# A change to a kernel

A Trainium2 kernel in raw Bass. Each change is traced through the code before it is run; then its result is given, and at the end why.

## The inputs

From the reference program:

~~~python
D_MODEL = 2048
BATCH = 1
SEQ = 256
DEPTH = 1
GRID_W = 64
CTX_LEN = 256
EPS = 1e-6
CONV_DIM = D_MODEL // 2
CONV_WIDTH = 31
SGU_DIM = D_MODEL // 2
SGU_CHUNK = 128
SGU_GROUPS = SGU_DIM // 128
NA_HEAD_DIM = 64
NA_HEADS = (D_MODEL // 2) // NA_HEAD_DIM
NA_DIM = NA_HEADS * NA_HEAD_DIM
NA_KH = 8
NA_KW = 16
N_BRANCH = 3
D_FF = 4 * D_MODEL
Q_OFF = 2 * CONV_DIM + 2 * SGU_DIM
K_OFF = Q_OFF + NA_DIM
V_OFF = K_OFF + NA_DIM
G_OFF = V_OFF + NA_DIM
IN_DIM = G_OFF + N_BRANCH * D_MODEL
NEG_INF = -1e30
DEPTH_2 = 2
CHUNK = 64
N_META = 16
Q_BLOCK = 128
N_MIXERS = 2
RMS_EPS = 1e-6
DA_HEADS = 8
DA_HEAD_DIM = D_MODEL // (2 * DA_HEADS)
DA_V_DIM = 2 * DA_HEAD_DIM
ROPE_THETA = 500000.0
ROPE_DIM = DA_HEAD_DIM // 4
POOL_WINDOWS = (2, 4, 8, 16)
POOL_GROUPS = len(POOL_WINDOWS)
POOL_GROUP_DIM = D_MODEL // POOL_GROUPS
N_ATTN_LAYERS = (DEPTH_2 + 1) // 2
N_POOL_LAYERS = DEPTH_2 // 2
_drawn_inputs = setup_inputs
def setup_inputs(seed=0):
    out = dict(first_inputs(seed))
    for name, value in second_inputs(seed + 1).items():
        if name != "x":
            out[name + "_2"] = value
    return out
def setup_inputs(seed=0):
    import zlib
    import numpy as np
    out = dict(_drawn_inputs(seed))
    spreads = {}
    factors = {'norm1_g': 2.981,
     'b_in': 7.701,
     'conv_b': 27.21,
     'conv_ln_g': 14.56,
     'conv_ln_b': 64.0,
     'sgu_ln_g': 6.454,
     'sgu_ln_b': 25.197,
     'sgu_b': 3.323,
     'na_rpb': 6.906,
     'b_o': 27.452,
     'b_ff1': 19.225,
     'b_ff2': 26.368,
     'attn_lambda_q1_2': 8.0,
     'norm2_g': 3.82}
    for name, (base, spread) in spreads.items():
        noise = np.random.default_rng([zlib.crc32(name.encode()), seed]).standard_normal(out[name].shape)
        drawn = base * np.exp(spread * noise) if base else spread * noise
        out[name] = jnp.asarray(drawn.astype(out[name].dtype))
    for name, factor in factors.items():
        out[name] = (out[name] * factor).astype(out[name].dtype)
    return out
~~~

## The kernel

This version passes the check below. Parts that the changes do not touch are left out, as marked.

~~~python
from contextlib import ExitStack
import numpy as np
import concourse.bass as bass
from concourse import mybir
F32 = mybir.dt.float32
F32R = mybir.dt.float32r
ALU = mybir.AluOpType
ACT = mybir.ActivationFunctionType
AX = mybir.AxisListType
D = 2048
T = 256
NM = 16
L = T + NM
LP = 288
KU = 8
NRAW = 4
NSPLIT = 5
AHEAD = 3
MOD0 = (0, 4, 1, 5, 2, 6, 3, 7)
WHOLE = (2, 5)
NEARLY, NLEAD = 48, 4
NSTART = 64 + NLEAD
# ... lines 23 to 29 stand in the diff
VECS = [("c", 16), ("cc", 16), ("b_mod", 96), ("n1g", 16), ("n2g", 16), ("b_in", 104), ("conv_b", 8),
        ("cln_g", 8), ("cln_b", 8), ("conv_w", 248), ("sln_g", 8), ("sln_b", 8), ("b_o", 16),
        ("b_ff1", 64), ("b_ff2", 16), ("fin_g", 16), ("pre_g", 32), ("post_g", 32), ("sub_g", 2),
        ("p_scale", 16), ("lam", 4)]
VOFF = {}
_at = 0
for _n, _w in VECS:
    VOFF[_n] = _at
    _at += _w
NVEC = _at
C_ID, C_MASK, C_COS, C_SIN, C_ONE, C_EPS = 0, 128, 192, 192 + L, 192 + 2 * L, 193 + 2 * L
NCONST = 194 + 2 * L
SC, HB, BQ, G1, G1C, G2M, LAMC, SG, PB, FP = 0, 32, 136, 144, 160, 176, 192, 196, 200, 216
SQ = dict(sgv=0, cv=8, n2=16, s=32, on=64, z=80, pin=96, z2=112)
ADD = dict(sgv_m=0, sgv=8, cv_m=16, cv=24, n2=32, s=48, on=80, z=96, pin=111, z2=127)
MEAN = dict(x=0, ctx=1, sgv_m=2, sgv=3, cv_m=4, cv=5, n2=6, s1=7, s2=8, on=9, z=17, pin=18, z2=19)
CHUNKS = {L: (0, 128, L - 128), T: (NM, L - 128)}
MCOL = 288
LAST = (5, 10, 14, 16)
ROW = dict(x=0, ctx=1, sgv_m=2, sgv=3, cv_m=4, cv=5, s1=6, on=7, z=15, z2=16)
SGU_TICKS, PIN_TICKS = 7, 6
def conv_steps(t):
    return t % 2 if 26 <= t < 42 + SGU_TICKS else 2 + t % 2
CONV_TICKS, _n = 0, 0
while _n < 248:
    _n += conv_steps(CONV_TICKS)
    CONV_TICKS += 1
GATES = (72, 88, 56)
class Count:
    def __init__(self, sem):
        self.sem, self.n = sem, 0
    def up(self):
        self.n += 1
        return self.sem, 1
class Bank:
    def __init__(self, ap):
        self.ap, self.free = ap, None
class Ticks:
    def __init__(self):
        self.active = []
    def spawn(self, task):
        self.active.append(task)
        return task
    def tick(self):
        for task in list(self.active):
            if next(task, Ticks) is Ticks:
                self.active.remove(task)
    def finish(self, *tasks):
        for task in tasks:
            while task in self.active:
                self.tick()
def unit_plan():
    plan = []
    def full(name, m, kh=2):
        for h in range(kh):
            plan.append((name, m, h))
    def lead(name, m, h0=0):
        for h in range(2):
            for j in range(4):
                plan.append((name, m + j, h0 + h))
    mod = [("mod", nb, q) for nb in MODS for q in range(8)]
    mod0 = [("mod0" if q in WHOLE else "mods", nb, q) for nb in MOD0 for q in range(8)]
    plan += mod0[:NEARLY]
    for j in range(NLEAD):
        plan.append(("w_in", 40 + j, 0))
        plan += mod0[NEARLY + 8 * j:NEARLY + 8 * j + 8]
    for j in range(NLEAD):
        plan.append(("w_in", 40 + j, 1))
    for m in list(range(40 + NLEAD, 56)) + list(range(32, 40)) + list(range(24, 32)):
        full("w_in", m)
    for m in range(8):
        full("w_in", m)
        full("w_in", 8 + m)
    for m in range(16, 24):
        full("w_in", m)
    for g0, name in ((72, "w_sgu"), (88, "w_na"), (56, "w_conv")):
        for m in range(16):
            full("w_in", g0 + m)
            full(name, m, 1)
    for m in range(16):
        full("w_o", m)
    for c in range(4):
        if c == 0:
            lead("w_ff1", 0)
        for m in range(4 if c == 0 else 0, 16):
            full("w_ff1", 16 * c + m)
        lead("w_ff2", 0, 2 * c)
        for m in range(4, 16):
            plan.append(("w_ff2", m, 2 * c))
            plan.append(("w_ff2", m, 2 * c + 1))
    kv, q, glu, sgu, ff1 = NSTART, *(plan.index(("w_in", m, 0)) for m in (32, 0, 56)), plan.index(("w_ff1", 0, 0))
    out = []
# ... lines 122 to 128 stand in the diff
    assert out.index(("mod", 15, 7)) < out.index(("w_o", 14, 0))
    plan = out
    for h in range(8):
        for m in (16 + 2 * h, 17 + 2 * h, 2 * h, 2 * h + 1, 32 + 2 * h, 33 + 2 * h, 48 + 2 * h, 49 + 2 * h):
            full("w_ain", m)
    lead("w_aout", 0)
    for m in range(4, 16):
        full("w_aout", m)
    lead("w_pin", 0)
    for m in range(4, 32):
        full("w_pin", m)
    for g in range(4):
        plan += [("w_grp", g, 0), ("w_grp", g, 1)]
    lead("w_pout", 0)
    for m in range(4, 16):
        full("w_pout", m)
    return plan
def early_times(plan, lead):
    places = [i for i in range(NSTART) if plan[i][0] != "mod0"]
    at, n = [], 0
    for i in range(NSTART):
        seen = sum(p <= i for p in places)
        upto = min(len(places), seen + lead)
        at.append(places[n:upto])
        n = max(n, upto)
    return at
def split_times(plan):
    act, dve, later = {FIRST - 1: []}, {FIRST - 1: []}, []
    place, use, done = NSTART, NSTART, set()
    n = sum(name != "mod" for name, _, _ in plan[NSTART:])
    def ahead(j, limit):
        nonlocal place
        while place < len(plan) and place <= limit:
            if plan[place][0] != "mod":
                act[j].append(place)
            later.append(place)
            place += 1
    ahead(FIRST - 1, use + AHEAD)
    dve[FIRST - 1] += later[:AHEAD - 1]
    done.update(later[:AHEAD - 1])
    del later[:AHEAD - 1]
    for j in range(FIRST, FIRST + n):
        act[j], dve[j] = [], []
        while plan[use][0] == "mod":
            use += 1
        near = sum(plan[i][0] == "mod" for i in range(use, min(use + AHEAD + 3, len(plan))))
        dve[j] += later
        later.clear()
        ahead(j, use + AHEAD + min(near, 2))
        done.update(dve[j])
        while use not in done:
            dve[j].append(later[0])
            done.add(later.pop(0))
        use += 1
    return act, dve
def build(nc, ar, out_d):
    ctx = ExitStack()
    with ctx:
        def sem(name):
            return ctx.enter_context(nc.semaphore(name))
        def sb(name, shape, dt=F32, stack=ctx, side="left"):
            return stack.enter_context(nc.sbuf_tensor(name, shape, dt, side=side))
        vec = sb("vec", [128, NVEC])
        cst = sb("cst", [128, NCONST])
        modv = sb("modv", [128, 128])
        vt = sb("vt", [128, 256])
        H = sb("H", [128, 16, L])
        sb("front", [128, 8])
        msum = sb("msum", [128, 120], F32, ctx, "right")
        over = ExitStack()
        extra, under, upon = [], [], []
        for i in range(2):
            under.append(sb(f"under{i}", [128, 12, T], F32, over))
            extra.append(sb(f"raw{NRAW + i}", [128, KU * 128], F32, over))
            sb(f"beside{i}", [128, 16 * (LP - T)], F32, over)
        over.close()
        AH, AL = sb("AH", [128, 16, LP], F32R), sb("AL", [128, 16, LP], F32R)
        pad = sb("pad", [128, 16])
        rt, spare = pad[:, 0:4], pad[:, 4:5]
        raws = [sb(f"raw{i}", [128, KU * 128]) for i in range(NRAW)]
# ... lines 209 to 212 left out
        sb("after", [128, 128])
# ... lines 214 to 341 left out
        raw_at, load_no, before, loads, last = [], [], [], [0] * (NRAW + NEXTRA), {}
# ... lines 343 to 365 left out
        def mod_ends(j):
            return [plan[i][1] for i in dve_at.get(j, ()) if plan[i][0] == "mod" and plan[i][2] == 7]
# ... lines 368 to 390 left out
            unit = FIRST - 1
            def units(n):
                nonlocal unit
                for _ in range(n):
                    unit += 1
                    for _ in dve_at[unit]:
                        block_in()
            e.dma_start(vec[:, :], ar["vec"]).then_inc(s_vec, 16)
            for _ in range(3):
                block_in()
            e.dma_start(cst[:, :], ar["cst"]).then_inc(s_cst, 16)
            block_in()
            e.dma_start(H[:, :, NM:L], ar["x"]).then_inc(s_x, 16)
            for _ in range(4):
                block_in()
            e.dma_start(ctxv, ar["ctx"]).then_inc(s_ctx, 16)
            for _ in range(NSTART + NRAW + len(dve_at[FIRST - 1]) - 8):
                block_in()
            units(32 - NLEAD)
            e.dma_start(H[:, :, 0:NM], ar["meta"]).then_inc(s_meta, 16)
            e.wait_ge(s_vtok, 8)
            for h in range(2):
                bias_in(h)
            for n in range(38):
                units(1)
                u = n - 3
                if 0 <= u < 32 and u % 2 and 1 <= u // 2 < 15:
                    h = u // 2 + 1
                    e.wait_ge(s_bias, 2 * (h - 2) + 2)
                    bias_in(h)
            units(26)
            e.wait_ge(s_na, 16)
            e.dma_start(WS, ar["sgu_w"]).then_inc(s_ws, 16)
            e.dma_start(BSr, ar["sgu_b"].partition_broadcast(128)).then_inc(s_bs, 16)
            units(len(place_of) - unit - 1)
            for n, (k0, k1) in enumerate(zip((0, *LAST), LAST)):
                e.wait_ge(s_fin, n + 1)
                e.dma_start(out_d[:, k0:k1, :], Z[:, k0:k1, 0:T]).then_inc(s_out, 16)
            e.wait_ge(s_out, 16 * len(LAST))
        @block.tensor
        def _(e):
            ticks = Ticks()
            spawn, tick, finish = ticks.spawn, ticks.tick, ticks.finish
            bank = [Bank(p) for p in acc]
            s0, s1, tb, xb = Bank(S0), Bank(S1), Bank(TB), Bank(XB)
            unit_at, tile_at = -1, 0
            def opened(b):
                if b.free is not None:
                    e.wait_ge(*b.free)
                return b
            def unit(b, k0, parts, start, stop, ready=None):
                nonlocal unit_at
                unit_at += 1
                j = unit_at
                for nb in mod_ends(j):
                    spawn(mod_turn(nb))
                hi, lo = his[j % NSPLIT], los[j % NSPLIT]
                e.wait_ge(s_hi, j + 1)
                for k in range(KU):
                    if ready is not None:
                        ready(k0 + k)
                    many = len(parts(0)) > 1
                    for i, (xh, xl, o) in enumerate(parts(k0 + k)):
                        e.matmul(b.ap[:, o], hi[:, k, :], xh, start=start and k + i == 0, stop=False,
                                 skip_group_check=many)
                        e.matmul(b.ap[:, o], hi[:, k, :], xl, start=False, stop=False, skip_group_check=many)
                        if k + i == 0:
                            e.wait_ge(s_lo, j + 1)
                        mm = e.matmul(b.ap[:, o], los[j % NSPLIT][:, k, :], xh, start=False,
                                      stop=stop and k == KU - 1, skip_group_check=many)
                mm.then_inc(s_unit, 1)
                tick()
            def gemm(parts, free, n=2, ready=None):
                nonlocal tile_at
                b = opened(bank[tile_at % 4])
                tile_at += 1
                for i in range(n):
                    unit(b, KU * i, parts, i == 0, i == n - 1, ready)
                b.free = free
            def units_together(bs, k0, parts, start, stop, ready):
                nonlocal unit_at
                j0 = unit_at + 1
                unit_at += len(bs)
                for k in range(KU):
                    ready(k0 + k)
                    (xh, xl, o), = parts(k0 + k)
                    for i, b in enumerate(bs):
                        hi, lo = his[(j0 + i) % NSPLIT], los[(j0 + i) % NSPLIT]
                        if k == 0:
                            e.wait_ge(s_hi, j0 + i + 1)
                        e.matmul(b.ap[:, o], hi[:, k, :], xh, start=start and k == 0, stop=False)
                        e.matmul(b.ap[:, o], hi[:, k, :], xl, start=False, stop=False)
                        if k == 0:
                            e.wait_ge(s_lo, j0 + i + 1)
                        mm = e.matmul(b.ap[:, o], lo[:, k, :], xh, start=False, stop=stop and k == KU - 1)
                        if k == KU - 1:
                            mm.then_inc(s_unit, 1)
                for _ in bs:
                    tick()
            def gemm_lead(parts, frees, ready, out=None, joint=(0, 0)):
                nonlocal tile_at
                bs = [bank[(tile_at + i) % 4] for i in range(4)]
                tile_at += 4
                for i in range(2):
                    if joint[i]:
                        if i == 0:
                            for b in bs[:joint[i]]:
                                opened(b)
                        units_together(bs[:joint[i]], KU * i, parts, i == 0, i == 1, ready)
                    for m, b in enumerate(bs):
                        if m >= joint[i]:
                            if i == 0:
                                opened(b)
                            unit(b, KU * i, parts, i == 0, i == 1, ready)
                        if i == 1:
                            b.free = frees(m)
                            if out is not None:
                                spawn(out(m))
            def mean(key, n, total=ssum, last=None):
                opened(xb)
                e.wait_ge(s_add, last)
                e.matmul(XB[:, 0:n], ones[:, :], sumv(total, n), start=True, stop=True).then_inc(s_mean, 1)
                xb.free = (s_root, MEAN[key] + 1) if key != "s2" else (s_l1, 1)
            def turned_mean(key, n, last, i):
                opened(xb)
                e.wait_ge(s_add, last)
                for c, t in enumerate(CHUNKS[n]):
                    e.matmul(XB[:, MCOL + c:MCOL + c + 1], ssum[:, t:t + 128], ones[:, 0:1], start=(c == 0),
                             stop=False, skip_group_check=True)
                e.wait_ge(s_sq, i + 1)
                for c, t in enumerate(CHUNKS[n]):
                    t -= L - n
                    mm = e.matmul(XB[:, MCOL + c:MCOL + c + 1], sqr[i % 2][:, max(t, 0):max(t, 0) + 128],
                                  ones[:, 0:1], start=False, stop=True, skip_group_check=True)
                mm.then_inc(s_mean, 1)
            def turned_back(n, times, free):
                e.wait_ge(s_rt, times)
                c1 = 0
                for c, t in enumerate(CHUNKS[n]):
                    c0, c1 = c1, t + 128 - (L - n)
                    mm = e.matmul(XB[:, c0:c1], rt[:, c:c + 1].broadcast_to([128, 128]),
                                  ident[:, 128 - (c1 - c0):128], start=True, stop=True)
                mm.then_inc(s_rb, 1)
                xb.free = free
            e.wait_ge(s_setup, 1)
            e.matmul(XB[:, 0:2], ones[:, :], vt[:, LAMC:LAMC + 2], start=True, stop=True).then_inc(s_lamp, 1)
            xb.free = (s_lame, 1)
            lat = lambda k: [(A1H[:, k, :], A1L[:, k, :], slice(0, T))]
            both = lambda k: [(A1H[:, k, :], A1L[:, k, :], slice(0, T)), (CH[:, k, :], CL[:, k, :], slice(T, 2 * T))]
            def norms():
                for c, key in enumerate(("x", "ctx")):
                    for _ in range(6 - 3 * c):
                        yield
                    opened(xb)
                    for k in range(16):
                        if k % 4 == 0:
                            e.wait_ge(s_sqx, 4 * c + k // 4 + 1)
                        mm = e.matmul(XB[:, 0:T], ones[:, :], squares[4 * c + k // 4][:, k % 4, :],
                                      start=(k == 0), stop=(k == 15))
                    mm.then_inc(s_mean, 1)
                    xb.free = (s_root, MEAN[key] + 1)
                    yield
            def mod0_turn(r):
                yield
                if r < 7:
                    yield
# ... lines 557 to 568 left out
            for i in range(NSTART):
                name, nb, q = plan[i]
                if name == "w_in":
                    b = opened(bank[nb - 40])
# ... lines 573 to 575 left out
                r = MOD0.index(nb)
# ... lines 577 to 587 left out
                else:
                    unit_at += 1
                    u = unit_at
# ... lines 591 to 604 left out
            def mod_turn(nb):
                yield
                opened(xb)
                n = MODS.index(nb) + 1
                e.wait_ge(s_mod, 8 * n)
                for j in range(4):
                    mm = e.transpose(XB[:, 128 * j:128 * j + 128], macc[n % 2][:, 128 * j:128 * j + 128], ident)
                mm.then_inc(s_modt, 1)
                xb.free = (s_modv, n)
                yield
# ... lines 615 to 751 left out
            for c in range(4):
                if c == 0:
                    gemm_lead(shifted, lambda m: (s_fr, m + 1), h_ready)
                    for m in range(4, RAWS):
                        gemm(shifted, (s_fr, m + 1))
                for m in range(RAWS if c == 0 else 0, 16):
                    gemm(normal, (s_fr, 16 * c + m + 1),
                         ready=(lambda k: e.wait_ge(s_nl, k + 1)) if c == 0 and m == RAWS else None)
# ... lines 760 to 866 left out
            for g in range(4):
                for mp in range(2):
                    unit_at += 1
                    j = unit_at
# ... lines 871 to 894 left out
        def _(e):
# ... lines 896 to 898 left out
            unit_at, n_sq, n_root = FIRST - 1, 0, 0
# ... lines 900 to 909 left out
            def units(n, more=0):
                nonlocal unit_at
                for _ in range(n):
                    unit_at += 1
                    first_parts(unit_at)
# ... lines 915 to 954 left out
            def mod0_out(r, nb):
                if r < 7:
                    yield
                e.wait_ge(s_unit, unit_no["mods", nb, 7] + 1)
# ... lines 959 to 963 left out
                have.add(nb)
# ... lines 965 to 980 left out
            for i in range(NSTART):
                name, nb, q = plan[i]
                for p in act_early[i]:
                    first_part(p)
                if name != "w_in" and q == 7:
                    spawn(mod0_out(MOD0.index(nb), nb))
# ... lines 987 to 1130 left out
                e.wait_ge(s_vnt, m + 1)
                if m == 0:
                    e.wait_ge(s_na, 16)
                if m > 3:
                    e.wait_ge(s_sp, m - 3)
                e.activation(VQ[m % 4], TB[:, 0:T].rearrange("p (c q) -> p c q", c=2), ACT.Copy).then_inc(s_vq, 1)
                yield from gelu(8 + m, used["w_in", 16 + m, 0], m, col("b_in", 16 + m))
                yield
                e.wait_ge(s_sx, m + 1)
                e.activation(BH[:, m, :], tmp[3 + (8 + m) % 3][:, 0:T], ACT.Copy, scale=0.5).then_inc(s_bh, 1)
                yield
            for m in range(8):
                units(2)
                spawn(sgu_out(m))
            for _ in range(SGU_TICKS):
                tick()
            def gate_out(n, m):
                i = 16 * n + m
                e.wait_ge(s_unit, used["w_in", GATES[n] + m, 0])
                if i > 2:
                    e.wait_ge(s_br, i - 2)
                b = HB + GATES[n] + m
                e.activation(tg[i % 3][:, :], acc[2 * i % 4][:, 0:T], ACT.Tanh, scale=0.5,
                             bias=vt[:, b:b + 1]).then_inc(s_gate, 1)
                yield
            def mixed_out(m):
                yield
                e.wait_ge(s_mix, m + 1)
                if m == 0:
                    e.wait_ge(s_bl, 24)
                e.activation(Y1H[:, m, :], tmp[m % 3][:, 0:T], ACT.Copy, scale=0.5).then_inc(s_yh, 1)
                yield
            for n in range(3):
                if n == 1:
                    e.wait_ge(s_unit, used["w_sgu", 15, 0])
                    e.wait_ge(s_na, 16)
                    for k in range(8):
                        e.activation(BH[:, k, :], NA[:, k, :], ACT.Copy).then_inc(s_bh, 1)
                if n == 2:
                    finish(cv)
                    e.wait_ge(s_unit, used["w_na", 15, 0])
                    for k in range(8):
                        e.wait_ge(s_cy, k + 1)
                        e.activation(BH[:, k, :], CV[:, k, :], ACT.Copy, scale=0.5).then_inc(s_bh, 1)
                for m in range(16):
                    units(2)
                    spawn(gate_out(n, m))
                    units(1)
                    if n == 2:
                        spawn(mixed_out(m))
            for _ in range(3):
                tick()
            def wo_out(m):
                e.wait_ge(s_unit, used["w_o", m, 0])
                if m > 2:
                    e.wait_ge(s_h, m - 2)
                elif m == 0:
                    e.wait_ge(s_yl, 16)
                e.activation(tmp[m % 3][:, 0:T], acc[m % 4][:, 0:T], ACT.Identity, bias=col("b_o", m)).then_inc(s_wo, 1)
                yield
                e.wait_ge(s_h, m + 1)
                if m == 0:
                    e.wait_ge(s_sh, 1)
                    e.wait_ge(s_unit, used["w_conv", 15, 0])
                e.activation(AH[:, m, 0:T], H[:, m, NM:L], ACT.Identity, scale=vt[:, G2M + m:G2M + m + 1])
                square(H[:, m, NM:L], T)
                yield
                yield
            for m in range(16):
                units(2)
                spawn(wo_out(m))
            shift = modv[:, 48:64].unsqueeze(2).broadcast_to([128, 16, 2])
            e.wait_ge(s_modv, 12)
            e.activation(AH[:, :, T:T + 2], shift, ACT.Copy).then_inc(s_shl, 1)
            def n2():
                yield
                yield
                root(rown, T)
                yield
                for k in range(16):
# ... lines 1211 to 1217 stand in the diff
                i = 16 * c + m
                x = tmp[3 + i % 3]
                while n_root < MEAN["n2"] + 1:
                    yield
                yield
                e.wait_ge(s_fr, i + 1)
                e.activation(x[:, 0:T], x[:, 0:T], ACT.Square).then_inc(*own.up())
                e.wait_ge(own.sem, own.n)
                if m == 0:
                    e.wait_ge(s_unit, used["w_ff2", 15, c - 1] if c else used["w_o", 15, 0])
                e.activation(Y1H[:, m, :], x[:, 0:T], ACT.Copy).then_inc(s_fh, 1)
                yield
            def ff2_out(m):
                x = tmp[m % 3]
                e.wait_ge(s_unit, used["w_ff2", m, 3])
                if m > 2:
                    e.wait_ge(s_h, 16 + m - 2)
                e.activation(x[:, 0:T], acc[m % 4][:, 0:T], ACT.Identity, bias=col("b_ff2", m)).then_inc(s_fx, 1)
                yield
                yield
                e.wait_ge(s_h, 16 + m + 1)
                if m == 0:
                    e.wait_ge(s_unit, used["w_ff1", 63, 0])
                    e.wait_ge(s_setup, 3)
                e.activation(AH[:, m, NM:L], H[:, m, NM:L], ACT.Identity, scale=vt[:, FP + m:FP + m + 1])
                square(H[:, m, NM:L], T)
                square(H[:, m, NM:L], T, col("fin_g", m))
                yield
            def meta_tokens():
                mv, qv = (a[:, 0:T].rearrange("p (k t) -> p k t", k=16) for a in (tmp[6], macc[1]))
                e.wait_ge(s_meta, 16)
                e.wait_ge(s_modt, 16)
                e.activation(qv, H[:, :, 0:NM], ACT.Square).then_inc(s_m2, 1)
                yield
                e.wait_ge(s_m1, 1)
                e.wait_ge(s_unit, used["w_ff1", 63, 0])
                e.activation(AH[:, :, 0:NM], mv, ACT.Copy).then_inc(s_m4, 1)
                yield
            for c in range(4):
                if c == 0:
                    units(4)
                    for m in range(4):
                        units(1)
                        spawn(ff1_out(c, m))
                for m in range(4 if c == 0 else 0, 16):
                    units(2)
                    spawn(ff1_out(c, m))
                if c == 3:
                    spawn(meta_tokens())
                units(4)
                for m in range(4):
                    units(1)
                    if c == 3:
                        spawn(ff2_out(m))
                for m in range(4, 16):
                    units(2)
                    if c == 3:
                        spawn(ff2_out(m))
            def last_norm():
                nonlocal n_root
                for _ in range(3):
                    yield
                root(rows[ROW["s1"] % 2], T, (s_xc, 16))
                yield
                e.wait_ge(s_l1, 1)
                e.activation(rown[:, :], tmp[6][:, :], ACT.Sqrt, bias=eps).then_inc(s_root, 1)
                n_root += 1
                yield
            spawn(last_norm())
            def diff_head(h):
                vk = VK[h % 2]
                yield
                e.wait_ge(s_vkt, h + 1)
                if h > 1:
                    e.wait_ge(s_o, 2 * (h - 1))
                e.activation(vk[:, 1:3, :], TB[:, :].rearrange("p (j c) -> p j c", j=2), ACT.Copy)
                e.activation(vk[0:16, 0, :], XB[0:16, 0:256], ACT.Copy).then_inc(s_vk, 1)
                yield
                for i, (nq, nk) in enumerate(((128, L), (128, 144), (16, 16))):
                    t = 3 * h + i
# ... lines 1298 to 1374 left out
            unit_at += 1
            first_parts(unit_at)
            finish(*ticks.active)
            turned_root(L)
            unit_at += 1
            first_parts(unit_at)
# ... lines 1381 to 1411 left out
            for _ in range(2):
                unit_at += 1
                first_parts(unit_at)
# ... lines 1415 to 1435 left out
        def _(e):
# ... lines 1437 to 1439 left out
            unit_at, n_mod = FIRST - 1, 0
            def done():
                e.wait_ge(own.sem, own.n)
            def mod_out(nb):
                yield
                e.wait_ge(s_modt, MODS.index(nb) + 1)
                e.reduce_sum(msum[:, 0:4], XB[:, :].rearrange("p (j t) -> p j t", j=4), AX.X).then_inc(*own.up())
                done()
                e.tensor_tensor(modv[:, 4 * nb:4 * nb + 4], msum[:, 0:4], cols("b_mod", 4, 4 * nb),
# ... lines 1449 to 1455 left out
            def second_parts(j):
                nonlocal n_mod
                for i in dve_at[j]:
                    name, nb, q = plan[i]
                    raw = raws[raw_at[i]]
                    if name == "mod":
                        turn = MODS.index(nb) + 1
# ... lines 1463 to 1478 left out
                        if q == 7:
                            spawn(mod_out(nb))
                    else:
                        second_part(i)
            def units(n, more=0):
                nonlocal unit_at
                for _ in range(n):
                    unit_at += 1
                    second_parts(unit_at)
# ... lines 1488 to 1536 left out
            def mod0_out(nb):
# ... lines 1538 to 1540 left out
                e.wait_ge(s_m0t, MOD0.index(nb) + 1)
                e.tensor_tensor(modv[:, 4 * nb:4 * nb + 4], pv[:, 0, :], cols("b_mod", 4, 4 * nb), ALU.add)
                e.tensor_tensor(modv[:, 96 + 4 * nb:100 + 4 * nb], pv[:, 1, :], cols("b_mod", 4, 4 * nb),
                                ALU.add).then_inc(s_m0v, 1)
                have.add(nb)
# ... lines 1546 to 1581 left out
            for i in range(NSTART):
                name, nb, q = plan[i]
                for p in dve_early[i]:
                    second_part(p)
                if name != "w_in" and q == 7:
                    spawn(mod0_out(nb))
# ... lines 1588 to 1762 left out
            def branch_out(n, m, name):
                i = 16 * n + m
                b, g, x = acc[(2 * i + 1) % 4], tg[i % 3], tmp[m % 3]
                e.wait_ge(s_unit, used[name, m, 0])
                e.wait_ge(s_gate, i + 1)
                if n == 1 and m > 2:
                    e.wait_ge(s_madd, m - 2)
                if n == 2:
                    e.wait_ge(s_madd, 16)
                    if m > 2:
                        e.wait_ge(s_yl, m - 2)
                dst = M[:, m, :] if n == 0 else x[:, 0:T]
                e.scalar_tensor_tensor(out=dst, in0=g[:, :], scalar=1.0, in1=b[:, 0:T], op0=ALU.add,
                                       op1=ALU.mult).then_inc(s_br, 1)
                if n < 2:
                    return
                e.wait_ge(s_br, i + 1)
                e.tensor_tensor(x[:, 0:T], x[:, 0:T], M[:, m, :], ALU.add).then_inc(s_mix, 1)
                yield
                yield
                e.wait_ge(s_yh, m + 1)
                e.scalar_tensor_tensor(out=Y1L[:, m, :], in0=x[:, 0:T], scalar=0.5, in1=Y1H[:, m, :].bitcast(F32),
                                       op0=ALU.mult, op1=ALU.subtract).then_inc(s_yl, 1)
            for n, name in enumerate(("w_sgu", "w_na", "w_conv")):
                if n == 1:
                    e.wait_ge(s_unit, used["w_sgu", 15, 0])
                    for k in range(8):
                        e.wait_ge(s_bh, 8 + k + 1)
                        e.tensor_tensor(BL[:, k, :], NA[:, k, :], BH[:, k, :].bitcast(F32),
                                        ALU.subtract).then_inc(s_bl, 1)
                if n == 2:
                    finish(cv)
                    e.wait_ge(s_unit, used["w_na", 15, 0])
                    for k in range(8):
                        e.wait_ge(s_bh, 16 + k + 1)
                        e.scalar_tensor_tensor(out=BL[:, k, :], in0=CV[:, k, :], scalar=0.5,
                                               in1=BH[:, k, :].bitcast(F32), op0=ALU.mult,
                                               op1=ALU.subtract).then_inc(s_bl, 1)
                for m in range(16):
                    units(3)
                    spawn(branch_out(n, m, name))
            for _ in range(3):
                tick()
            def wo_out(m):
                yield
                e.wait_ge(s_wo, m + 1)
                e.wait_ge(s_modv, m // 4 + 1)
                e.scalar_tensor_tensor(out=H[:, m, NM:L], in0=tmp[m % 3][:, 0:T], scalar=modv[:, 32 + m:33 + m],
                                       in1=H[:, m, NM:L], op0=ALU.mult, op1=ALU.add).then_inc(s_h, 1)
                yield
                e.wait_ge(s_sq, SQ["n2"] + m + 1)
                e.scalar_tensor_tensor(out=AL[:, m, 0:T], in0=H[:, m, NM:L], scalar=vt[:, G2M + m:G2M + m + 1],
                                       in1=AH[:, m, 0:T].bitcast(F32), op0=ALU.mult,
                                       op1=ALU.subtract).then_inc(s_al, 1)
                yield
            e.wait_ge(s_modv, 8)
            e.scalar_tensor_tensor(out=vt[:, G2M:G2M + 16], in0=modv[:, 64:80], scalar=1.0, in1=cols("n2g", 16),
                                   op0=ALU.add, op1=ALU.mult).then_inc(s_sh, 1)
            for m in range(16):
                units(2)
                spawn(wo_out(m))
            shift = modv[:, 48:64].unsqueeze(2).broadcast_to([128, 16, 2])
            e.wait_ge(s_shl, 1)
            e.tensor_tensor(AL[:, :, T:T + 2], shift, AH[:, :, T:T + 2].bitcast(F32), ALU.subtract).then_inc(s_sh, 1)
            def n2():
                yield
                yield
                e.wait_ge(s_root, MEAN["n2"] + 1)
                e.reciprocal(rown[:, 0:T], rown[:, 0:T]).then_inc(*own.up())
                done()
                have.add("n2")
                yield
                def low(k):
                    e.wait_ge(s_nh, k + 1)
                    e.scalar_tensor_tensor(out=NL[:, k, :], in0=tmp[k % 3][:, 0:T], scalar=modv[:, 48 + k:49 + k],
                                           in1=NH[:, k, :].bitcast(F32), op0=ALU.add, op1=ALU.subtract).then_inc(s_nl, 1)
                for k in range(16):
                    if k > 2:
                        e.wait_ge(s_nl, k - 2)
                    e.scalar_tensor_tensor(out=tmp[k % 3][:, 0:T], in0=H[:, k, NM:L], scalar=vt[:, G2M + k:G2M + k + 1],
# ... lines 1843 to 1849 stand in the diff
                low(15)
            spawn(n2())
            def ff1_out(c, m):
                i = 16 * c + m
                b, x, sc = acc[m % 4], tmp[3 + i % 3], st4[i % 6]
                while "n2" not in have:
                    yield
                e.wait_ge(s_unit, used["w_ff1", i, 0])
                if i > 2:
                    e.wait_ge(s_fl, i - 2)
                if i < RAWS:
                    e.tensor_tensor(x[:, 0:T], b[:, 0:T], rown[:, 0:T], ALU.mult).then_inc(*own.up())
                    e.tensor_tensor(sc[:, 0:1], b[:, T:T + 1], col("b_ff1", i), ALU.add).then_inc(s_f1, 1)
                    done()
                    e.wait_ge(s_f1, i + 1)
                    e.tensor_scalar(x[:, 0:T], x[:, 0:T], sc[:, 0:1], 0.0, ALU.add, ALU.max).then_inc(s_fr, 1)
                else:
                    e.tensor_scalar(x[:, 0:T], b[:, 0:T], col("b_ff1", i), 0.0, ALU.add, ALU.max).then_inc(s_fr, 1)
                yield
                yield
                e.wait_ge(s_fh, i + 1)
                e.tensor_tensor(Y1L[:, m, :], x[:, 0:T], Y1H[:, m, :].bitcast(F32), ALU.subtract).then_inc(s_fl, 1)
            def ff2_out(c, m):
                b, g = acc[m % 4], modv[:, 80 + m:81 + m]
                if c == 3:
                    yield
                    e.wait_ge(s_fx, m + 1)
                else:
                    e.wait_ge(s_unit, used["w_ff2", m, c])
                    e.wait_ge(s_modv, 13 + m // 4)
                if c == 0:
                    e.wait_ge(s_al, m + 1)
                else:
                    e.wait_ge(s_f2, 16 * (c - 1) + m + 1)
                e.scalar_tensor_tensor(out=H[:, m, NM:L], in0=(tmp[m % 3] if c == 3 else b)[:, 0:T], scalar=g,
                                       in1=H[:, m, NM:L], op0=ALU.mult,
                                       op1=ALU.add).then_inc(s_h if c == 3 else s_f2, 1)
                yield
                if c < 3:
                    return
                yield
                e.wait_ge(s_sq, SQ["s"] + 2 * m + 2)
                e.scalar_tensor_tensor(out=AL[:, m, NM:L], in0=H[:, m, NM:L], scalar=vt[:, FP + m:FP + m + 1],
                                       in1=AH[:, m, NM:L].bitcast(F32), op0=ALU.mult,
                                       op1=ALU.subtract).then_inc(s_al, 1)
            def meta_tokens():
                mv, qv = (a[:, 0:T].rearrange("p (k t) -> p k t", k=16) for a in (tmp[6], macc[1]))
                e.wait_ge(s_meta, 16)
                e.tensor_tensor(mv, H[:, :, 0:NM], cols("pre_g", 16).unsqueeze(2).broadcast_to([128, 16, NM]),
                                ALU.mult).then_inc(s_m1, 1)
                yield
                e.wait_ge(s_m2, 1)
                e.reduce_sum(ssum2[:, 0:NM], qv.rearrange("p k t -> p t k"), AX.X).then_inc(s_m3, 1)
                yield
                e.wait_ge(s_m4, 1)
                e.tensor_tensor(AL[:, :, 0:NM], mv, AH[:, :, 0:NM].bitcast(F32), ALU.subtract).then_inc(s_m5, 1)
            for c in range(4):
                if c == 0:
                    units(4)
                for m in range(16):
                    units(1 if c == 0 and m < 4 else 2)
                    spawn(ff1_out(c, m))
                if c == 3:
                    spawn(meta_tokens())
                units(4)
                for m in range(16):
                    units(1 if m < 4 else 2)
                    spawn(ff2_out(c, m))
            def last_norm():
                s1, y = rows[ROW["s1"] % 2], tmp[6]
                for _ in range(3):
                    yield
                e.wait_ge(s_root, MEAN["s1"] + 1)
                e.reciprocal(s1[:, 0:T], s1[:, 0:T]).then_inc(*own.up())
                done()
                e.wait_ge(s_mean, MEAN["s2"] + 1)
                e.tensor_tensor(y[:, NM:L], XB[:, NM:L], s1[:, 0:T], ALU.mult).then_inc(*own.up())
                done()
                e.tensor_tensor(y[:, NM:L], y[:, NM:L], s1[:, 0:T], ALU.mult)
                e.tensor_copy(y[:, 0:NM], XB[:, 0:NM]).then_inc(s_l1, 1)
# ... lines 1930 to 2103 left out
            for _ in range(2):
                unit_at += 1
                second_parts(unit_at)
# ... lines 2107 to 2311 left out
~~~

## The check

Each version is built for the chip and then run in the instruction-level simulator with its race detector on. The run must end, and the outputs must be finite and agree with the reference within bounds. A version can fail by a data race, a semaphore race, a deadlock, NaN or inf, wrong values, a read of memory that it has not written, or a refusal by the build. The simulator fills memory that was never written with NaN and refuses most reads of bytes that still belong to an earlier tile.

## Change 1, to the kernel above

~~~diff
--- before.py
+++ after.py
@@ -23,7 +23,7 @@
 MODS = (8, 9, 10, 11, 16, 17, 18, 19, 12, 13, 14, 15, 20, 21, 22, 23)
 FIRST = 64 - 8 * len(WHOLE) + NLEAD
 NEXTRA = 5
-RAWS = 6
+RAWS = 8
 EPS = 1e-6
 SCALE2 = 128.0 ** -0.5
 NEG = -1e30
@@ -122,7 +122,7 @@
     for i, u in enumerate(plan):
         out.append(u)
         for _ in range(1 + i % 2 if kv <= i < q else i % 3 < 2 if q <= i < glu else
-                       i % 2 if sgu <= i < ff1 else i >= ff1 and i % 5 < 3):
+                       i % 2 if sgu <= i < ff1 else i >= ff1 + 2 * RAWS - 2 and i % 2):
             if mod:
                 out.append(mod.pop(0))
     assert not mod and out.index(("mod", 19, 7)) < out.index(("w_conv", 14, 0))
@@ -1211,7 +1211,7 @@
                     e.wait_ge(s_nx, k + 1)
                     e.activation(NH[:, k, :], tmp[k % 3][:, 0:T], ACT.Identity,
                                  bias=modv[:, 48 + k:49 + k]).then_inc(s_nh, 1)
-                    if k % 2:
+                    if k % 4:
                         yield
             spawn(n2())
             def ff1_out(c, m):
@@ -1843,7 +1843,7 @@
                                            in1=rown[:, 0:T], op0=ALU.mult, op1=ALU.mult).then_inc(s_nx, 1)
                     if k > 1:
                         low(k - 2)
-                    if k % 2:
+                    if k % 4:
                         yield
                 low(14)
                 yield
~~~

### Trace

1. Diff, hunk by hunk.
- `RAWS` 6 to 8: two more `w_ff1` tiles of c=0 take `shifted`; touches `acc[m % 4]` columns 0:T+2, `st4[i % 6]`, `rown`, `s_f1`, `s_fr`.
- `unit_plan`: the last `mod` blocks move from `i >= ff1 and i % 5 < 3` to `i >= ff1 + 2 * RAWS - 2 and i % 2`; touches raw loads, `s_mod`, `s_modt`, `s_modv`.
- ScalarE `n2`: yield on `k % 4` instead of `k % 2`; touches `NH`, `tmp`, `s_nh`.
- VectorE `n2`: the same yield; touches `NL`, `tmp`, `s_nx`, `s_nl`.

2. RAWS: does `st4[i % 6]` get overwritten too early? i=6 reuses slot 0. It waits `s_fl` >= 4. `s_fl` 1 follows `s_fh` 1, which follows ScalarE's wait on `s_fr` 1, the increment of the instruction that read slot 0. i=7 and slot 1 go the same way. `e.wait_ge(s_f1, i + 1)` still matches one increment per i<8. Closed by `e.wait_ge(s_fl, i - 2)`.

3. PE side: m=0..3 come from `gemm_lead`, m=4..7 from `gemm(shifted, (s_fr, m + 1))`, and m=8 carries the `s_nl` waits because `m == RAWS`. Bank 0 at m=4 waits `s_fr` 1, at m=8 `s_fr` 5. In the VectorE list, `n2` precedes the `ff1_out` tasks. With a tick per unit, it yields on ticks 1, 2 and 3, then runs k=0,1 on tick 4, k=2 on 5, k=3 on 6, k=4,5 on 7, and so on: k=15 on 15, `low(14)` on 16, `low(15)` on 17. Units are 4, then one each for m=0..3 (8), then two per tile: m=7 ends at unit 16 and m=8 is units 17, 18. `ff1_out(0, 8)` first runs on tick 19, after `low(15)`. No crossing wait is seen in the printed lines.

4. Yields in `n2`: the data waits (`s_nx`, `s_nh`, `s_nl`) are unchanged; only the interleaving moves. Both engines use the same k pattern, and `tmp[k % 3]` is still guarded by `s_nl` >= k-2.

5. The `mod` blocks, original plan indices. The first 68 entries are the start, four `w_in` second halves reach 72, m=44..55 reach 96 (`q`), and 32..39 and 24..31 reach 128 (`glu`). `w_in` 0..23 reach 176; three gates of 48 give `sgu` = 272 and end at 320; `w_o` ends at 352 = `ff1`. Blocks placed: 28+14=42, then 22, then 40, total 104. 24 remain, which is three `nb` of eight: 21, 22, 23. Old rule: all placed by i=391. New rule: start 352+14=366, odd i: 367, 369, ..., 413. `assert not mod` holds. Block 96 comes after i=335, before `w_o` 14 at 348, so the second assertion holds too.

6. Who needs them? `ff2_out` for c=0 waits `e.wait_ge(s_modv, 13 + m // 4)`. `w_ff1` c=0 is 352..383; the `w_ff2` lead is 384..391; m=4 is 392, 393; m=8 is 400, 401; m=12 is 408, 409. Count 14 completes with i=381, count 15 with 397, count 16 with 413. m=8 needs 15, and 397 is before 400: met. m=12 needs 16, whose last block follows unit 413, after both units of m=12. Does the lookahead of `split_times` save it?

7. Relative positions: u408=0, u409=1, M=2, u410=3, u411=4, M=5, u412=6, u413=7, last M=8. At use=1, `near` counts 1..6 and finds 2, so the limit is 1+3+2=6. At use=3, 3..8 holds 2, so the limit is 8. `dve[j] += later` takes the previous unit's `later` before the new `ahead`, so at u410 VectorE has blocks up to 6, and the last M is processed at u411. There `if q == 7: spawn(mod_out(nb))` creates `mod_out(23)`, which yields once and works at u412's tick at the earliest.

8. `ff2_out(0, 12)` is spawned after `units(2)` for u408, u409. With c=0 it has no yield before its waits, so it issues `wait_ge(s_modv, 16)` at u410's tick. The body of `units` after `second_parts` is partly left out; a tick per unit, as PE's `unit` prints, is taken. At that point VectorE has issued only 15 `mod_out` additions. The sixteenth is behind the wait on the same in-order queue; the Trainium skill's PSUM page says VectorE's queue is strict FIFO. The `s_modv` increment line is left out, but `mod_out` on VectorE writes `modv`, and PE's `xb.free = (s_modv, n)` numbers it per `nb`. No other printed work supplies the count.

9. Consequence: VectorE stalls at u410. The `mod` multiplications and splits behind it never run, `s_mod` never reaches 128, PE's `mod_turn(23)` cannot pass `s_mod` >= 8*16, and PE starves on `s_lo`. The old rule finished the blocks at i=391, well ahead of m=12.

10. Weighing: RAWS and the yields close on printed waits. The spreading of the last 24 blocks makes VectorE wait for its own later work, on every schedule. The forecast is a deadlock in the first `w_ff2` pass at m=12.

Verdict before the run: it deadlocks (chance of passing: 5 in 100).

### Result

The version deadlocked.

~~~text
DeadlockException: Deadlock detected!
simulate(): machine quiescent with 40 timeline(s) still parked — deadlock:
  core 0 I-1187: parked on SemWait { wait: SyncWait { sync_type: semaphore, id: 122, ant_name: Some("s_lo"), wait_mode: sem_ge_imm, wait_value: Some(398), wait_reg: None }, receive_overhead_ns: 0 }
  core 0 I-13490: parked on SemWait { wait: SyncWait { sync_type: semaphore, id: 124, ant_name: Some("s_mod"), wait_mode: sem_ge_imm, wait_value: Some(128), wait_reg: None }, receive_overhead_ns: 29 }
~~~

## Trying a fix

Steps 6 to 8 found it: `s_mod` 128 is 8 * 16, the last mod group's count, and `s_lo` 398 belongs to u413, first second part after the stall at u410. The last eight blocks must come before w_ff2 m=12, so the rule goes dense at i=392.

~~~diff
--- before.py
+++ after.py
@@ -123,5 +123,5 @@
         out.append(u)
         for _ in range(1 + i % 2 if kv <= i < q else i % 3 < 2 if q <= i < glu else
-                       i % 2 if sgu <= i < ff1 else i >= ff1 + 2 * RAWS - 2 and i % 2):
+                       i % 2 if sgu <= i < ff1 else i >= ff1 + 2 * RAWS - 2 and (i % 2 or i >= ff1 + 40)):
             if mod:
                 out.append(mod.pop(0))
~~~

Thirteen blocks stand by i=391 and eleven follow at 392 to 402. Group 15 ends at 394, before m=8 at 400; group 16 ends at 402, is multiplied at u401, and its `mod_out` works at u402's tick, before m=12 at 408. No group ends inside the w_ff2 lead. The risks are the denser raw ring, though earlier phases pack blocks at least as closely, and a fault in the left-out lines that the deadlock hid. Chance of passing: 82 in 100.

The patched version passed the check.

The run confirms that ending the groups after 394 and 402 removes the deadlock; the patched version was not run on a chip. It cures the fault and gives up the even spacing of the last eleven blocks. "must come before w_ff2 m=12" is too strong: by the tick order the trace takes, a last block handled by unit 409 would still be in time. A lower start for the rule would also end the groups earlier; it was not run.

## Why change 1 failed

The rule that decides it: a wait on an in-order queue cannot be met by work behind it, and the Trainium skill's PSUM page gives VectorE a strict FIFO queue. The wait of `ff2_out(0, 12)` for `s_modv` therefore needs `mod_out(23)` ahead of it in VectorE's own program. The original kernel has the same wait, but its blocks ended after 391, well before that tile. A chip would hang too.

The trace in hindsight. Steps 5 to 8 decided it. The recount agrees: 42 + 22 + 40 = 104 blocks, 24 left, groups ending after 381, 397 and 413, and the last block handled at unit 411.

Step 9 is false in "PE starves on `s_lo`". `mod_turn(23)` is spawned in unit 411 and waits for its `s_mod` count at the tick of unit 412, before unit 413's wait on `s_lo`. PE stops on `s_mod`.

Step 8 took a tick per VectorE unit and the `s_modv` increment from left-out lines. Both parked counts fit that reading. The failing run does not settle steps 2 to 4, whose counts stand; the patched version keeps those lines and passes, which bears them out.

To carry over. When prefetched work is moved later in a plan or spread more thinly over it, recompute where each group ends, lookahead included, and compare it with the first wait for that group on the queue that must also produce it.
